# A change to a kernel

A Trainium2 kernel in raw Bass. Each change is traced through the code before it is run; then its result is given, and at the end why.

## The inputs

From the reference program:

~~~python
D_MODEL = 1024
BATCH = 1
SEQ = 256
DEPTH = 2
CTX_LEN = 256
GRID_W = 64
N_HEADS = 8
QK_NOPE = 64
QK_ROPE = 32
QK_DIM = QK_NOPE + QK_ROPE
V_DIM = 64
Q_LORA = 384
KV_LORA = 256
ROPE_BASE = 10000.0
Q_BLOCK = 128
ATTN_W = N_HEADS * V_DIM
ATTN_SCALE = QK_DIM ** -0.5
POOL_WINDOWS = (2, 4, 8, 16)
POOL_GROUPS = 4
POOL_GC = 128
POOL_W = POOL_GROUPS * POOL_GC
FFT_GROUPS = 4
FFT_GC = 128
FFT_W = FFT_GROUPS * FFT_GC
N_BRANCH = 3
OFF_Q = 0
OFF_KV = OFF_Q + Q_LORA
OFF_KR = OFF_KV + KV_LORA
OFF_POOL = OFF_KR + QK_ROPE
OFF_FFT = OFF_POOL + POOL_W
OFF_GATE = OFF_FFT + FFT_W
IN_COLS = OFF_GATE + N_BRANCH * D_MODEL
D_FF = 2816
N_EXPERTS = 8
TOP_K = 2
D_FF_EXPERT = 2816
N_DENSE = (DEPTH + 1) // 2
N_MOE = DEPTH // 2
EPS = 1e-6
kernel_name = "hybrid_mla_pool_fourier_moe_dit"
_drawn_inputs = setup_inputs
def setup_inputs(seed: int = 0) -> dict:
    key = jax.random.key(seed)
    ks = iter(jax.random.split(key, 40))
    D = D_MODEL
    def nrm(shape, scale):
        return jax.random.normal(next(ks), shape, jnp.float32) * scale
    def gain(shape):
        return 1.0 + nrm(shape, 0.02)
    return {
        'x': nrm((BATCH, SEQ, D), 1.0),
        'c': nrm((BATCH, D), 1.0),
        'ctx': nrm((BATCH, CTX_LEN, D), 1.0),
        'c_ctx': nrm((D,), 1.0),
        'w_mod': nrm((DEPTH, D, 6 * D), 0.5 * D ** -0.5),
        'b_mod': nrm((DEPTH, 6 * D), 0.02),
        'g_norm1': gain((DEPTH, D)),
        'w_in': nrm((DEPTH, D, IN_COLS), D ** -0.5),
        'b_gate': nrm((DEPTH, N_BRANCH * D), 0.02),
        'g_q': gain((DEPTH, Q_LORA)),
        'w_uq': nrm((DEPTH, Q_LORA, N_HEADS, QK_DIM), Q_LORA ** -0.5),
        'g_kv': gain((DEPTH, KV_LORA)),
        'w_ukv': nrm((DEPTH, KV_LORA, N_HEADS, QK_NOPE + V_DIM), KV_LORA ** -0.5),
        'w_pool': nrm((DEPTH, POOL_GROUPS, POOL_GC, POOL_GC), POOL_GC ** -0.5),
        's_pool': 1.0 + nrm((DEPTH, POOL_W), 0.1),
        'w_oa': nrm((DEPTH, ATTN_W, D), ATTN_W ** -0.5),
        'w_ob': nrm((DEPTH, POOL_W, D), POOL_W ** -0.5),
        'w_oc': nrm((DEPTH, FFT_W, D), FFT_W ** -0.5),
        'w_out': nrm((DEPTH, D, D), D ** -0.5),
        'g_norm2': gain((DEPTH, D)),
        'ffn_w1': nrm((N_DENSE, D, D_FF), D ** -0.5),
        'ffn_w3': nrm((N_DENSE, D, D_FF), D ** -0.5),
        'ffn_w2': nrm((N_DENSE, D_FF, D), D_FF ** -0.5),
        'moe_router': nrm((N_MOE, D, N_EXPERTS), D ** -0.5),
        'moe_bias': nrm((N_MOE, N_EXPERTS), 0.01),
        'moe_w1': nrm((N_MOE, N_EXPERTS, D, D_FF_EXPERT), D ** -0.5),
        'moe_w3': nrm((N_MOE, N_EXPERTS, D, D_FF_EXPERT), D ** -0.5),
        'moe_w2': nrm((N_MOE, N_EXPERTS, D_FF_EXPERT, D), D_FF_EXPERT ** -0.5),
        'g_final': gain((D,)),
    }
def setup_inputs(seed=0):
    import zlib
    import numpy as np
    out = dict(_drawn_inputs(seed))
    spreads = {}
    factors = {'ctx': 3.38,
     'g_norm1': 5.706,
     'b_gate': 8.0,
     'g_q': 8.0,
     'g_kv': 8.0,
     'g_norm2': 3.626,
     'moe_bias': 3.604,
     'g_final': 2.732}
    for name, (base, spread) in spreads.items():
        noise = np.random.default_rng([zlib.crc32(name.encode()), seed]).standard_normal(out[name].shape)
        drawn = base * np.exp(spread * noise) if base else spread * noise
        out[name] = __import__('jax').numpy.asarray(drawn.astype(out[name].dtype))
    for name, factor in factors.items():
        out[name] = (out[name] * factor).astype(out[name].dtype)
    return out
~~~

## The kernel

This version passes the check below. Parts that the changes do not touch are left out, as marked.

~~~python
import concourse.bass as bass
from concourse import mybir
from concourse.alu_op_type import AluOpType as ALU
ACT = mybir.ActivationFunctionType
F32 = mybir.dt.float32
F32R = mybir.dt.float32r
I32 = mybir.dt.int32
U32 = mybir.dt.uint32
AX = mybir.AxisListType.X
P = 128
D = 1024
KD = D // P
SEQ = 256
T = 2 * SEQ
DEPTH = 2
HEADS = 8
NOPE = 64
ROPE = 32
# ... lines 19 to 22 left out
KQ = Q_LORA // P
KKV = KV_LORA // P
SCALE = float(QK) ** -0.5
GROUPS = 4
PAD = 8
# ... lines 28 to 30 left out
BRANCHES = 3
FF = 2816
NF = FF // P
EXPERTS = 8
EPS = 1e-6
MODS = 6 * KD
SPLIT_BLOCKS = 16
# ... lines 38 to 44 stand in the diff
UP_FIRST = 12
DOWN = [list(range(UP_FIRST)), list(range(UP_FIRST, NF))]
USLOTS = UP_FIRST
CW = 256
CHUNKS = FF // CW
STEPS = ("ga", "gb", "w")
UNITS = len(STEPS) * CHUNKS
PAIR = 2
SLOTS = 128
MOE_UNITS = EXPERTS * UNITS + 1
# ... lines 55 to 57 left out
def split_stream():
    tiles = []
    for layer in range(DEPTH):
        tiles += [(("in", layer, j), KD) for j in range(NT)]
        tiles += [(("gate", layer, m), KD) for m in range(KD * BRANCHES)]
        tiles += [(("out", layer, j), KD) for j in range(KD)]
        if layer == 0:
            for half, ks in enumerate(DOWN):
                tiles += [((name, i), KD) for i in ks for name in ("upg", "upu")]
                tiles += [(("down", half, j), len(ks)) for j in range(KD)]
    return tiles
class Walk:
    def __init__(self):
        self.first, at, ends = {}, 0, set()
        for key, n in split_stream():
# ... lines 73 to 77 left out
        self.units = at // SPLIT_BLOCKS
# ... lines 79 to 81 left out
        self.number = {b: n + 1 for n, b in enumerate(self.marks)}
    def tile(self, *key):
        return self.number[self.first[key + ("end",)]]
    def unit(self, u):
# ... lines 86 to 99 stand in the diff
    "in_evac": NT - 1, "kr": 4, "lsq": KKV + KQ, "lss": KKV + KQ, "lvar": 2, "lstd": 2, "lrstd": 2, "lnorm": KKV + KQ,
    "fa_full": 2 * GROUPS, "fg": 2 * GROUPS, "fb_full": 2 * GROUPS, "br_c": 2 * GROUPS,
    "pads": 1, "win": sum(g + 3 for g in range(GROUPS)), "mixed": GROUPS, "pool_full": GROUPS, "br_b": GROUPS,
    "v_full": T // P, "v_sb": T // P, "qk_full": HEADS, "qk_rows": 2 * HEADS, "q_rope": 3 * HEADS,
# ... lines 104 to 110 stand in the diff
    "e_in": 16 * PASS_UNITS // STAGE, "e_hi_done": PASS_UNITS, "e_lo_done": PASS_UNITS, "e_used": PASS_UNITS,
    "et": _CHUNKS, "em": _CHUNKS, "eu": _CHUNKS + 2, "tr_full": _CHUNKS + 1, "ehT_hi": _CHUNKS + 1, "ehT_lo": _CHUNKS + 1,
# ... lines 113 to 116 left out
def load_order(walk, direct_at):
    out, seen = [], set()
    def add(item):
        if item not in seen:
            seen.add(item)
            out.append(item)
# ... lines 123 to 139 stand in the diff
            add(("d", direct_at[key]))
# ... lines 141 to 158 stand in the diff
    direct = direct_stream()
    direct_at = {key: n for n, key in enumerate(direct)}
    base = -(-nc.sbuf_base // 32) * 32
    end = nc.sbuf_usable_end
    class Region:
        def __init__(self, at):
            self.at = at
        def take(self, name, shape, dtype=F32):
            size = 4
            for n in shape[1:]:
                size *= n
            t = nc.alloc_sbuf_tensor_at(name, shape, dtype, offset=self.at)
            self.at = -(-(self.at + size) // 32) * 32
            assert self.at <= end, (name, self.at - end)
            return t
    fixed = Region(base)
    xT = fixed.take("xT", [P, KD, T])
    ones = fixed.take("ones", [P, P])
    ident = fixed.take("ident", [P, P])
    iota = fixed.take("iota", [P, P])
    before = fixed.take("before", [P, P])
    cond_in = fixed.take("cond_in", [P, KD, 2])
    cond_t = fixed.take("cond_t", [P, KD, 2])
    cond = fixed.take("cond", [P, KD, 2])
    mod = fixed.take("mod", [P, DEPTH, 2, MODS])
    b_mod = fixed.take("b_mod", [P, DEPTH, MODS])
    gains = fixed.take("gains", [P, 2 * DEPTH + 1, KD])
# ... lines 186 to 191 left out
    router = fixed.take("router", [P, KD, EXPERTS])
    r_bias = fixed.take("r_bias", [P, EXPERTS])
    stat = fixed.take("stat", [P, 4, 4])
    phase = fixed.at
    dense = Region(phase)
    stage = dense.take("stage", [P, 3, SPLIT_BLOCKS * P])
# ... lines 198 to 205 stand in the diff
    inv_n = dense.take("inv_n", [P, GROUPS, SEQ])
    free = dense.at
    mixer = Region(free)
# ... lines 209 to 213 left out
    early = Region(mixer.at)
# ... lines 215 to 225 left out
    gate = late.take("gate", [P, 2, T])
    gm = late.take("gm", [P, T])
    nr = Region(free)
    sq = nr.take("sq", [P, 2, T])
    var = nr.take("var", [P, T])
    std = nr.take("std", [P, T])
# ... lines 232 to 237 stand in the diff
    ff = Region(free)
    u_hi = ff.take("u_hi", [P, USLOTS, T], F32R)
# ... lines 240 to 252 left out
    y_hi = ex.take("y_hi", [P, D], F32R)
    y_lo = ex.take("y_lo", [P, D], F32R)
# ... lines 255 to 274 left out
    ps = [nc.alloc_psum_tensor(f"ps{b}", [P, 512], F32) for b in range(8)]
# ... lines 276 to 279 left out
    def S(name):
        if name not in sems:
            sems[name] = nc.alloc_semaphore(name)
# ... lines 283 to 290 stand in the diff
            return S("v_full"), earlier("v_full", layer) + T // P
        if kind == "head":
            return S("qk_full"), earlier("qk_full", layer) + 2 * (rest[0] + 1)
# ... lines 294 to 300 left out
    def items(layer):
        tiles = range(4) if layer == 0 else (2, 3)
        return [(h, q, SEQ if q < 2 else T) for h in range(HEADS) for q in tiles]
# ... lines 304 to 308 left out
    def nth(tag):
        return [t for t, _ in norms].index(tag)
    def x_done(tag):
        return {
# ... lines 313 to 336 stand in the diff
            if n >= DIRECT:
                s, v = direct_used(n - DIRECT)
                sp.wait_ge(s, v)
            sp.dma_start(dw[:, n % DIRECT, :, :], A["direct"][n]).then_inc(S(f"direct_in{n % DIRECT}"), 16)
        def load_split(u):
# ... lines 342 to 350 stand in the diff
            if p == 1:
                sp.wait_ge(S("x_add"), KD * (EXPERTS + 1))
            def load(v0, w, at):
                sp.wait_ge(S("e_lo_done"), passed("e_lo_done", p) + v0 + (w + 1))
                sp.dma_start(estage[:, w % STAGE, :], at).then_inc(S(f"e_in{w % STAGE}"), 16)
# ... lines 356 to 360 left out
            for v in range(EXPERTS * UNITS + 1, PASS_UNITS):
                sp.wait_ge(S("e_lo_done"), passed("e_lo_done", p) + (v + 1))
                sp.sem_inc(S(f"e_in{v % STAGE}"), 16)
        experts(0)
        sp.wait_ge(S("most_ready"), 1)
# ... lines 366 to 368 left out
        sp.wait_ge(S("out_ready"), KD)
        sp.dma_start(A["out"], o_fin[:, :, :]).then_inc(S("out_written"), 16)
        sp.wait_ge(S("out_written"), 16)
    @block.scalar
    def _(act):
        split_at = [0]
        def split_hi(upto):
            while split_at[0] < min(upto, walk.units):
                u = split_at[0]
                act.wait_ge(S(f"split_in{u % 3}"), 16 * (u // 3 + 1))
                if u >= DENSE_SPLIT:
                    act.wait_ge(S("walked"), walk.unit(u - DENSE_SPLIT))
# ... lines 381 to 383 left out
        def norm(tag, first):
            n = T - first
            for k in range(KD):
# ... lines 387 to 390 left out
                act.activation(sq[:, k % 2, 0:n], xT[:, k, first:T], ACT.Square).then_inc(S("norm_sq"), 1)
            act.wait_ge(S("norm_var"), 1 * nth(tag) + 1)
            act.activation(std[:, 0:n], var[:, 0:n], ACT.Sqrt).then_inc(S("norm_std"), 1)
            if tag == "fin":
                for k in range(KD):
                    act.wait_ge(S("norm_nt"), KD * nth("fin") + k + 1)
                    act.activation(o_fin[:, k, :], nt[:, k % 2, 0:n], ACT.Copy,
                                   scale=gains[:, 2 * DEPTH, k:k + 1]).then_inc(S("out_ready"), 1)
# ... lines 399 to 403 left out
            def hi(k):
                act.wait_ge(S("norm_hf"), 2 * KD * nth(tag) + len(parts) * (k + 1))
                act.activation(h_hi[:, k, first:T], hslot(k, n), ACT.Copy).then_inc(S("norm_hhi"), 1)
            act.wait_ge(S("norm_coef"), 2 * nth(tag) + 2)
# ... lines 408 to 418 left out
        act.wait_ge(S("cond_in"), 16)
        act.activation(cond_t[:, :, :], cond_in[:, :, :], ACT.Tanh, scale=0.5).then_inc(S("cond_t"), 1)
        for layer in range(DEPTH):
            lc = c0(layer)
            norm(f"n1_{layer}", 0)
            for j, name in enumerate(TILES):
# ... lines 425 to 430 left out
                if name.startswith("kv"):
                    dst = pkv[:, int(name[2]), a:T]
# ... lines 433 to 541 left out
        def experts(p):
# ... lines 543 to 573 left out
            with act.Fori(0, EXPERTS // PAIR) as e2:
# ... lines 575 to 577 left out
                for w in range(PAIR * UNITS):
                    x, c, kind = w // UNITS, w % UNITS // 3, STEPS[w % 3]
# ... lines 580 to 594 left out
            act.sem_inc(S("e_hi_done"), PASS_UNITS - EXPERTS * UNITS - SPLIT)
# ... lines 596 to 603 left out
    def _(dve):
# ... lines 605 to 612 left out
        def norm(tag, first):
            n = T - first
            dve.wait_ge(S("norm_ss"), KD * nth(tag) + KD)
            dve.tensor_scalar(var[:, 0:n], ps[6][:, 0:n], 1.0 / D, EPS, ALU.mult, ALU.add).then_inc(S("norm_var"), 1)
# ... lines 617 to 624 left out
            for k in range(KD):
# ... lines 626 to 630 left out
                dve.tensor_tensor(nt[:, k % 2, 0:n], xT[:, k, first:T], rstd[:, 0:n], ALU.mult).then_inc(S("norm_nt"), 1)
# ... lines 632 to 634 left out
                lo(KD - 2)
                lo(KD - 1)
# ... lines 637 to 659 stand in the diff
            lc = c0(layer)
            norm(f"n1_{layer}", 0)
            for j, name in enumerate(TILES):
# ... lines 663 to 668 stand in the diff
                        .then_inc(S("kr"), 1)
                    dve.wait_ge(S("kr"), earlier("kr", layer) + 2)
                    dve.tensor_tensor(kT[64:96, 0, :], kT[64:96, 0, :], kT[64:96, 1, :], ALU.add)\
# ... lines 672 to 680 left out
                if name == "fft2":
# ... lines 682 to 686 left out
                    for i in range(KKV + KQ):
                        s0 = 0 if i < KKV else lc
                        rows = pkv[:, i, :] if i < KKV else pq[:, i - KKV, s0:T]
                        gain = g_kv[:, layer, i:i + 1] if i < KKV else g_q[:, layer, i - KKV:i - KKV + 1]
                        if i in (0, KKV):
                            dve.wait_ge(S("lrstd"), earlier("lrstd", layer) + (1 if i == 0 else 2))
# ... lines 693 to 701 stand in the diff
                    dve.wait_ge(S("fb_full"), earlier("fb_full", layer) + n + 1)
                    if n == 0:
# ... lines 704 to 706 left out
            todo = items(layer)
# ... lines 708 to 719 left out
            def row_max(n):
                _, _, keys = todo[n]
# ... lines 722 to 726 left out
            def normalise(n):
                _, _, keys = todo[n]
# ... lines 729 to 749 left out
            for m in range(KD * BRANCHES):
# ... lines 751 to 753 left out
                dve.wait_ge(S("gate"), earlier("gate", layer) + m + 1)
# ... lines 755 to 760 left out
                else:
                    if b == 1 and j >= 1:
                        dve.wait_ge(S("y_sum"), earlier("y_sum", layer) + j)
                    dve.scalar_tensor_tensor(gm[:, 0:T - lc], gate[:, m % 2, 0:T - lc], 1.0, o, ALU.add, ALU.mult)\
                        .then_inc(S("o_used"), 1)
# ... lines 766 to 771 stand in the diff
                    .then_inc(S("y_lo"), 1)
            for j in range(KD):
                split_lo(walk.units_up_to("out", layer, j) + 1)
                dve.wait_ge(S("walked"), walk.tile("out", layer, j))
                for s in streams(layer):
                    at = s * SEQ
                    ins = dve.scalar_tensor_tensor(xT[:, j, at:at + SEQ], ps[4 + j % 2][:, at - lc:at - lc + SEQ],
                                                   mod[:, layer, s, 2 * KD + j:2 * KD + j + 1],
                                                   xT[:, j, at:at + SEQ], ALU.mult, ALU.add)
                ins.then_inc(S("x_mix"), 1)
                if layer == DEPTH - 1 and j == KD - 1:
                    dve.wait_ge(S("lo_done"), walk.units)
                    dve.sem_inc(S("e_lo_done"), STAGE)
            norm(f"n2_{layer}", lc)
            if layer == 0:
                for half, ks in enumerate(DOWN):
                    for i in ks:
# ... lines 789 to 795 left out
                        dve.wait_ge(S("walked"), walk.tile("upu", i))
                        if i >= 2:
                            dve.wait_ge(S("u_hi"), i - 1)
                        dve.scalar_tensor_tensor(fu[:, i % 2, :], fm[:, :], 0.5, ps[2 + i % 2][:, :], ALU.mult, ALU.mult)\
                            .then_inc(S("fu"), 1)
                        split_lo(walk.units_up_to("upu", i) + 2)
                        dve.wait_ge(S("u_hi"), i + 1)
                        dve.tensor_tensor(u_lo[:, i % USLOTS, :], fu[:, i % 2, :], u_hi[:, i % USLOTS, :], ALU.subtract)\
                            .then_inc(S("u_lo"), 1)
                    for j in range(KD):
                        split_lo(walk.units_up_to("down", half, j) + 1)
                        dve.wait_ge(S("walked"), walk.tile("down", half, j))
                        if half == 1:
                            dve.wait_ge(S("x_ffn"), j + 1)
                        for s in (0, 1):
                            at = s * SEQ
                            ins = dve.scalar_tensor_tensor(xT[:, j, at:at + SEQ], ps[4 + j % 2][:, at:at + SEQ],
# ... lines 813 to 818 stand in the diff
                coefs(1, 1)
        chain = [0]
# ... lines 821 to 825 left out
        for t in range(2):
# ... lines 827 to 833 left out
            dve.tensor_tensor(mask[:, t, :], rt_one[:, t, 0, :], rt_one[:, t, 1, :], ALU.add).then_inc(S("mask"), 1)
# ... lines 835 to 850 left out
        def experts(p):
# ... lines 852 to 857 left out
            def select(e, x, first=False):
                if not first:
                    dve.wait_ge(S("st_full"), passed("st_full", p) + e + x)
                for t in range(2):
                    at = posm[:, p, t, 0:1] if first else posm[:, p, t, bass.ds(e + x, 1)]
                    dve.tensor_scalar(sel[:, t, :], iota[:, :], at, None, ALU.is_equal).then_inc(S("sel"), 1)
# ... lines 864 to 872 left out
            def rows_lo(e, x):
                slot = w_slot[:, (x - 1) % 2:(x - 1) % 2 + 1]
                dve.wait_ge(S("w_slot"), passed("w_slot", p) + e + (x + 1))
                for f in range(2):
                    dve.wait_ge(S("y_hi_e"), passed("y_hi_e", p) + e * 2 + (2 * x + f + 1))
                    dve.scalar_tensor_tensor(y_lo[:, f * 512:f * 512 + 512], ps[3 + f][:, :], slot,
                                             y_hi[:, f * 512:f * 512 + 512], ALU.mult, ALU.subtract).then_inc(S("y_lo_e"), 1)
            def add_rows(e, x, k4):
                dve.wait_ge(S("sc_full"), passed("sc_full", p) + e * 4 + (4 * x + k4 + 5))
                for i in range(2):
                    kk = 2 * k4 + i
                    dve.scalar_tensor_tensor(xT[:, kk, SEQ:T], ps[5 + k4 % 2][:, i * SEQ:(i + 1) * SEQ],
                                             mod[:, 1, 1, 5 * KD + kk:5 * KD + kk + 1], xT[:, kk, SEQ:T],
                                             ALU.mult, ALU.add).then_inc(S("x_add"), 1)
# ... lines 887 to 896 left out
            with dve.Fori(0, EXPERTS // PAIR) as e2:
# ... lines 898 to 900 left out
                for w in range(PAIR * UNITS):
                    x, c, kind = w // UNITS, w % UNITS // 3, STEPS[w % 3]
# ... lines 903 to 926 left out
            dve.sem_inc(S("e_lo_done"), PASS_UNITS - EXPERTS * UNITS - SPLIT)
# ... lines 928 to 934 left out
        dve.sem_inc(S("experts_done"), 1)
# ... lines 936 to 944 stand in the diff
            def step(ins):
# ... lines 946 to 951 stand in the diff
                src = rows
                for a in range(g + 1):
                    reach = 1 << a
                    start = (2 << a) - 1
                    dst = win[:, a % 2, s0:2, :]
# ... lines 957 to 959 left out
                dst = win[:, (g + 1) % 2, s0:2, 0:SEQ]
                for s in range(s0, 2):
                    step(pool.tensor_tensor(win[:, (g + 1) % 2, s, 0:SEQ], win[:, g % 2, s, at:at + SEQ], inv_n[:, g, :], ALU.mult))
                if g == 0:
                    pool.wait_ge(S("lnorm"), earlier("lnorm", layer) + KKV + KQ)
# ... lines 965 to 970 stand in the diff
        def block_passes(out, key, k, rhs_hi, rhs_lo, first, last):
            b = at[0]
            assert walk.first[key] + k == b or k < 0
# ... lines 974 to 984 left out
        def direct_unit(key):
# ... lines 986 to 1005 stand in the diff
            for j, name in enumerate(TILES):
# ... lines 1007 to 1016 left out
                if name == "fft0":
                    for i in range(KKV + KQ):
                        s0 = 0 if i < KKV else lc
                        first, last = i in (0, KKV), i in (KKV - 1, KKV + KQ - 1)
# ... lines 1021 to 1030 stand in the diff
                if n == 0:
                    pe.wait_ge(S("in_evac"), earlier("in_evac", layer) + 5 + GROUPS)
# ... lines 1033 to 1054 left out
            slot = direct_unit(("pool", layer))
            for g in range(GROUPS):
                pe.wait_ge(S("mixed"), earlier("mixed", layer) + g + 1)
                if g < 2:
                    pe.wait_ge(S("br_c"), earlier("br_c", layer) + len(todo))
# ... lines 1060 to 1063 left out
            slot = direct_unit(("v", layer))
            pe.wait_ge(S("lnorm"), earlier("lnorm", layer) + KKV + KQ)
            pe.wait_ge(S("fg"), earlier("fg", layer) + len(todo))
# ... lines 1067 to 1075 left out
            def head(h):
                slot = direct_unit(("head", layer, h // 2))
                if h == 0:
                    pe.wait_ge(S("in_evac"), earlier("in_evac", layer) + NT - 1)
# ... lines 1080 to 1100 left out
            def turn(n):
                _, _, keys = todo_a[n]
# ... lines 1103 to 1110 left out
            def values(n):
                h, q, keys = todo_a[n]
                pe.wait_ge(S("pT"), earlier("pT", layer) + n + 1)
                if n % per == 0:
                    if h < 2:
                        pe.wait_ge(S("mods"), 4)
# ... lines 1117 to 1132 left out
            for m in range(KD * BRANCHES):
# ... lines 1134 to 1137 left out
                else:
                    pe.wait_ge(S("gate"), earlier("gate", layer) + m - 1)
                for k in range(KD):
                    block_passes(ps[m % 2][:, 0:T - lc], ("gate", layer, m), k, h_hi[:, k, lc:T], h_lo[:, k, lc:T], k == 0, k == KD - 1)
                slot = direct_unit(("proj", layer, m // 2))
# ... lines 1143 to 1145 left out
                else:
                    pe.wait_ge(S("o_used"), earlier("o_used", layer) + m - 1)
# ... lines 1148 to 1153 stand in the diff
                else:
                    pe.wait_ge(S("x_mix"), earlier("x_mix", layer) + j - 1)
                for k in range(KD):
# ... lines 1157 to 1162 stand in the diff
                    for i in ks:
                        if i < 2:
                            pe.wait_ge(S("o_used"), KD * BRANCHES)
                        else:
                            pe.wait_ge(S("fu"), i - 1)
                        for w, key in enumerate(("upg", "upu")):
                            for k in range(KD):
# ... lines 1170 to 1177 stand in the diff
                        else:
                            pe.wait_ge(S("x_ffn"), KD * half + j - 1)
                        if j == 0:
# ... lines 1181 to 1187 stand in the diff
                ins = pe.matmul(ps[7][:, t * 8:t * 8 + 8], hslot(k, SEQ)[:, t * P:(t + 1) * P], router[:, k, :], start=(k == 0), stop=(k == KD - 1))
        ins.then_inc(S("lg_full"), 1)
        pe.wait_ge(S("norm_hlo"), KD * nth("n2_1") + KD)
        for n in range(8):
# ... lines 1192 to 1194 left out
            else:
                pe.wait_ge(S("gate"), earlier("gate", 1) + KD * BRANCHES)
# ... lines 1197 to 1205 left out
        pe.matmul(ps[7][:, 48:56], ones[:, :], mask[:, 1, :], start=False, stop=True).then_inc(S("cnt_full"), 1)
        pe.wait_ge(S("htok"), 8)
        pe.wait_ge(S("most_ready"), 1)
        def experts(p):
# ... lines 1210 to 1212 left out
            else:
                pe.sem_inc(S("sc_full"), 4)
# ... lines 1215 to 1256 left out
            def down(c_, pc, c, v0, w):
                hi, lo = split_unit(v0, w)
                pe.wait_ge(S("ehT_lo"), passed("ehT_lo", p) + c_ + (pc + 2))
                for i in range(2):
                    a_hi, a_lo = ehT_hi[:, pc % 2, i, :], ehT_lo[:, pc % 2, i, :]
                    first, last = c == 0 and i == 0, c == CHUNKS - 1 and i == 1
# ... lines 1263 to 1324 left out
def _blocks(w):
    k, c = w.shape[0] // P, w.shape[1] // P
    return w.reshape(k, P, c, P).transpose(0, 2, 1, 3)
def _constants():
    import numpy as np
    t = np.arange(SEQ)
    half = ROPE // 2
# ... lines 1332 to 1335 left out
    rope = np.zeros((P, T), np.float32)
# ... lines 1337 to 1343 left out
    dft_c = np.concatenate([np.cos(a), np.sin(a)], axis=1) / np.sqrt(P)
    b = 2 * np.pi * np.outer(t, t) / SEQ
    dft_l = np.stack([np.cos(b), -np.sin(b)], axis=1) / np.sqrt(SEQ)
    dft_l = dft_l.reshape(2, P, 2, SEQ).transpose(1, 0, 2, 3)
    inv_n = np.zeros((P, GROUPS, SEQ), np.float32)
# ... lines 1349 to 1352 left out
    out = {
        "ones": np.ones((P, P)), "ident": np.eye(P), "iota": np.tile(np.arange(P), (P, 1)),
# ... lines 1355 to 1357 left out
def layout(i):
# ... lines 1359 to 1374 left out
        at = {"kv": off_kv, "q": 0, "fft": off_fft, "pool": off_pool}[name[:-1]] + g * P
        return w[:, at:at + P]
    split = []
    for key, _ in split_stream():
        kind = key[0]
# ... lines 1380 to 1387 left out
        elif kind in ("upg", "upu"):
# ... lines 1389 to 1394 left out
    split = np.concatenate(split, axis=0)
    split = split.reshape(-1, SPLIT_BLOCKS, P, P).transpose(0, 2, 1, 3).reshape(-1, P, SPLIT_BLOCKS * P)
    direct = []
# ... lines 1398 to 1406 stand in the diff
            unit[:] = v.transpose(1, 0, 2).reshape(P, DIRECT_BLOCKS, P)
        elif kind == "head":
# ... lines 1409 to 1415 left out
        else:
            for x in range(2):
                j, b = divmod(2 * key[2] + x, BRANCHES)
# ... lines 1419 to 1424 stand in the diff
    down = i["moe_w2"][0].reshape(EXPERTS, CHUNKS, 2, P, D).transpose(0, 1, 3, 2, 4).reshape(EXPERTS * CHUNKS, P, 2 * D)
    moe = np.zeros((MOE_UNITS, P, 2 * D), np.float32)
    moe[0:-1:3] = up[:, :, 0].reshape(EXPERTS * CHUNKS, P, 2 * D)
# ... lines 1428 to 1430 left out
    gains = np.concatenate([np.stack([i["g_norm1"], i["g_norm2"]], axis=1).reshape(2 * DEPTH, D), i["g_final"][None]], axis=0)
    x = np.concatenate([i["ctx"][0], i["x"][0]], axis=0)
    out = {
        "x": cols(x).transpose(0, 2, 1), "cond": cols(np.stack([i["c_ctx"], i["c"][0]], axis=0)).transpose(0, 2, 1),
        "b_mod": cols(i["b_mod"]), "gains": cols(gains), "b_gate": cols(i["b_gate"]), "s_pool": cols(i["s_pool"]),
# ... lines 1436 to 1442 stand in the diff
    import concourse.bacc as bacc
    import numpy as np
# ... lines 1445 to 1453 left out
~~~

## The check

Each version is built for the chip and then run in the instruction-level simulator with its race detector on. The run must end, and the outputs must be finite and agree with the reference within bounds. A version can fail by a data race, a semaphore race, a deadlock, NaN or inf, wrong values, a read of memory that it has not written, or a refusal by the build. The simulator fills memory that was never written with NaN and refuses most reads of bytes that still belong to an earlier tile.

## Change 1, to the kernel above

~~~diff
--- before.py
+++ after.py
@@ -38,7 +38,7 @@
 DIRECT_BLOCKS = 8
 STAGE = 6
 SPLIT = 3
-DIRECT = 4
+DIRECT = 2
 DENSE_SPLIT = 2
 TILES = ["kv0", "kv1", "kr", "q0", "q1", "q2"] + [f"fft{g}" for g in range(GROUPS)] + [f"pool{g}" for g in range(GROUPS)]
 NT = len(TILES)
@@ -86,14 +86,42 @@
         return self.number[SPLIT_BLOCKS * (u + 1) - 1]
     def units_up_to(self, *key):
         return self.first[key + ("end",)] // SPLIT_BLOCKS + 1
+EARLY_MODS = 2 * KD
+GC = 512
+GT = GC // P
+GROUP_UNITS = KD // 2
+MOD_GROUPS = [(0, g) for g in range(EARLY_MODS // GT, MODS // GT)] + [(1, g) for g in range(MODS // GT)]
+def mod_streams(layer, g):
+    return (1,) if layer == 1 and g >= 2 * KD // GT else (0, 1)
+def mod_plan():
+    plan = {("in", 0, j): 1 for j in range(12)}
+    plan |= {("gate", 0, m): 1 for m in range(2, 22)}
+    plan |= {("out", 0, j): 1 for j in range(KD)}
+    plan |= {("upu", i): 2 for i in range(UP_FIRST)}
+    plan |= {("down", 0, j): 1 for j in range(KD)}
+    plan |= {("upu", i): 1 for i in range(UP_FIRST, UP_FIRST + 8)}
+    return plan
+MOD_FLUSH = [("in", 0, NT - 1), ("gate", 0, KD * BRANCHES - 1), ("upu", NF - 1)]
+def sum_plan():
+    tiles = [key for key, _ in split_stream()]
+    plan, done, at = {}, 0, 0
+    for key in tiles:
+        at += mod_plan().get(key, 0)
+        upto = (at if key in MOD_FLUSH else at - 3) // GROUP_UNITS
+        if upto > done:
+            plan[key] = list(range(done, upto))
+            done = upto
+    assert done == len(MOD_GROUPS)
+    return plan
+def flushed(n):
+    tiles = [key for key, _ in split_stream()]
+    return sum(len(v) for key, v in sum_plan().items() if tiles.index(key) <= tiles.index(MOD_FLUSH[n]))
 def direct_stream():
-    out = [("mod", 0, j) for j in range(MODS)]
+    out = []
     for layer in range(DEPTH):
         out += [("pool", layer), ("v", layer)]
         out += [("head", layer, n) for n in range(HEADS // 2)]
         out += [("proj", layer, n) for n in range(KD * BRANCHES // 2)]
-        if layer == 0:
-            out += [("mod", 1, j) for j in range(MODS)]
     return out
 _ITEMS = HEADS * T // P
 FIRST_LAYER = {
@@ -104,7 +132,7 @@
     "s_full": _ITEMS, "max": _ITEMS, "neg_max": _ITEMS, "prob": _ITEMS, "rden": _ITEMS, "pn": _ITEMS,
     "t_full": _ITEMS, "pT": _ITEMS, "pv": _ITEMS, "br_a": HEADS,
     "gate": KD * BRANCHES, "o_full": KD * BRANCHES, "o_used": KD * BRANCHES, "y_part": KD, "y_sum": KD,
-    "y_hi": KD, "y_lo": KD, "x_mix": KD, "mods": 4,
+    "y_hi": KD, "y_lo": KD, "x_mix": KD, "mods": 6,
 }
 _CHUNKS, _GATHERS = EXPERTS * CHUNKS, EXPERTS + 1
 FIRST_PASS = {
@@ -123,17 +151,16 @@
     def tile(*key):
         for u in range(walk.first[key] // SPLIT_BLOCKS, walk.first[key + ("end",)] // SPLIT_BLOCKS + 1):
             add(("s", u))
-    def mods(layer, first, last):
-        for j in range(first, last):
-            add(("d", direct_at[("mod", layer, j)]))
-    mods(0, 0, 2 * KD)
+    plan = mod_plan()
+    groups = [0]
+    def mods(*key):
+        for _ in range(plan.get(key, 0)):
+            out.append(("g", groups[0]))
+            groups[0] += 1
     for layer in range(DEPTH):
         for j in range(NT):
             tile("in", layer, j)
-            if layer == 0:
-                mods(0, 2 * KD + 2 * j, 2 * KD + 2 * j + 2)
-        if layer == 0:
-            mods(0, 2 * KD + 2 * NT, MODS)
+            mods("in", layer, j)
         for m in range(2 * DENSE_SPLIT):
             tile("gate", layer, m)
         for key in [("pool", layer), ("v", layer)] + [("head", layer, n) for n in range(HEADS // 2)]:
@@ -141,18 +168,21 @@
         for m in range(KD * BRANCHES):
             tile("gate", layer, m)
             add(("d", direct_at[("proj", layer, m // 2)]))
+            mods("gate", layer, m)
         for j in range(KD):
             tile("out", layer, j)
+            mods("out", layer, j)
         if layer == 0:
             for half, ks in enumerate(DOWN):
                 for i in ks:
                     tile("upg", i)
                     tile("upu", i)
-                    mods(1, 2 * i, 2 * i + 2)
+                    mods("upu", i)
                 for j in range(KD):
                     tile("down", half, j)
-            mods(1, 2 * NF, MODS)
-    assert len(out) == walk.units + len(direct_at)
+                    mods("down", half, j)
+    assert groups[0] == GROUP_UNITS * len(MOD_GROUPS)
+    assert len(out) == walk.units + len(direct_at) + groups[0]
     return out
 def build(nc, A):
     walk = Walk()
@@ -198,8 +228,11 @@
     whi = dense.take("whi", [P, DENSE_SPLIT, SPLIT_BLOCKS, P], F32R)
     wlo = dense.take("wlo", [P, DENSE_SPLIT, SPLIT_BLOCKS, P], F32R)
     dw = dense.take("dw", [P, DIRECT, DIRECT_BLOCKS, P])
+    mw_a = Region(dense.at).take("mw_a", [P, EARLY_MODS // 2, KD, P])
     h_hi = dense.take("h_hi", [P, KD, T], F32R)
     h_lo = dense.take("h_lo", [P, KD, T], F32R)
+    gw = dense.take("gw", [P, 2, 2, GC])
+    acc = dense.take("acc", [P, 2, 2, GC])
     rope = dense.take("rope", [P, T])
     dft_c = dense.take("dft_c", [P, 2 * P])
     dft_l = dense.take("dft_l", [P, 2, 2, SEQ])
@@ -232,6 +265,7 @@
     rstd = nr.take("rstd", [P, T])
     nt = nr.take("nt", [P, 2, T])
     hf = nr.take("hf", [P, KD, SEQ])
+    mw_b = Region(nr.at).take("mw_b", [P, EARLY_MODS // 2, KD, P])
     lr = Region(free)
     lsq = lr.take("lsq", [P, 2, T])
     lstd = lr.take("lstd", [P, 2, T])
@@ -283,8 +317,6 @@
         return sems[name]
     def direct_used(n):
         kind, layer, *rest = direct[n]
-        if kind == "mod":
-            return S("mod_tile"), MODS * layer + rest[0] + 1
         if kind == "pool":
             return S("pool_full"), earlier("pool_full", layer) + GROUPS
         if kind == "v":
@@ -313,24 +345,35 @@
             "n1_0": (S("x_in"), 16), "n2_0": (S("x_mix"), KD), "n1_1": (S("x_ffn"), 2 * KD),
             "n2_1": (S("x_mix"), 2 * KD), "fin": None,
         }[tag]
-    CONSTS = 17
+    EARLY_CONSTS = 7
+    TABLES = 9
+    FLUSH_TILES = [EARLY_MODS, EARLY_MODS + GT * flushed(0), MODS]
     ctx_block = nc.Block()
     block = ctx_block.__enter__()
     @block.sync
     def _(sp):
         small = [
-            (cond_in, A["cond"]), (ones, A["ones"]), (b_mod, A["b_mod"]), (gains, A["gains"]),
+            (ones, A["ones"]), (b_mod, A["b_mod"]), (gains, A["gains"]),
             (b_gate, A["b_gate"]), (s_pool, A["s_pool"]), (g_q, A["g_q"]), (g_kv, A["g_kv"]),
-            (router, A["router"]), (r_bias, A["r_bias"]), (ident, A["ident"]), (iota, A["iota"]),
-            (before, A["before"]), (rope, A["rope"]), (dft_c, A["dft_c"]), (dft_l, A["dft_l"]),
-            (inv_n, A["inv_n"]),
         ]
-        assert len(small) == CONSTS
+        tables = [
+            (rope, A["rope"]), (dft_c, A["dft_c"]), (dft_l, A["dft_l"]), (inv_n, A["inv_n"]), (ident, A["ident"]),
+            (router, A["router"]), (r_bias, A["r_bias"]), (iota, A["iota"]), (before, A["before"]),
+        ]
+        assert len(small) == EARLY_CONSTS and len(tables) == TABLES
         def load_small(t, a):
             full = tuple(slice(None) for _ in t.shape)
             return sp.dma_start(t[full], a)
-        load_small(*small[0]).then_inc(S("cond_in"), 16)
+        load_small(cond_in, A["cond"]).then_inc(S("cond_in"), 16)
+        load_small(*small[0]).then_inc(S("consts"), 16)
+        def load_early_mods(q):
+            for j in range(4 * q, 4 * q + 4):
+                dst = (mw_a, mw_b)[j // (EARLY_MODS // 2)][:, j % (EARLY_MODS // 2), :, :]
+                sp.dma_start(dst, A["early"][j]).then_inc(S(f"early_in{q}"), 16)
+        load_early_mods(0)
         sp.dma_start(xT[:, :, :], A["x"]).then_inc(S("x_in"), 16)
+        for q in range(1, EARLY_MODS // 4):
+            load_early_mods(q)
         for t, a in small[1:]:
             load_small(t, a).then_inc(S("consts"), 16)
         def load_direct(n):
@@ -342,9 +385,16 @@
             if u >= 3:
                 sp.wait_ge(S("lo_done"), u - 2)
             sp.dma_start(stage[:, u % 3, :], A["split"][u]).then_inc(S(f"split_in{u % 3}"), 16)
-        for kind, n in load_order(walk, direct_at):
+        for at, (kind, n) in enumerate(load_order(walk, direct_at)):
+            if at == 3:
+                for t, a in tables:
+                    load_small(t, a).then_inc(S("tables"), 16)
             if kind == "d":
                 load_direct(n)
+            elif kind == "g":
+                if n >= 2:
+                    sp.wait_ge(S("group_used"), n - 1)
+                sp.dma_start(gw[:, n % 2, :, :], A["groups"][n]).then_inc(S(f"group_in{n % 2}"), 16)
             else:
                 load_split(n)
         def experts(p):
@@ -637,23 +687,27 @@
         def coefs(layer, i):
             for s in (0, 1):
                 at = (3 * i + 1) * KD
+                if (layer, i, s) == (1, 1, 0):
+                    dve.sem_inc(S("norm_coef"), 1)
+                    continue
                 dve.scalar_tensor_tensor(coef[:, 2 * layer + i, s, :], mod[:, layer, s, at:at + KD], 1.0,
                                          gains[:, 2 * layer + i, :], ALU.add, ALU.mult)\
                     .then_inc(S("norm_coef"), 1)
         def mods(layer, first, last):
-            dve.wait_ge(S("mod_tile"), MODS * layer + last)
             rows = ps[7][:, 0:2 * MODS].rearrange("p (j s) -> p j s", s=2)
             for s in (0, 1):
-                dve.tensor_tensor(mod[:, layer, s, first:last], rows[:, first:last, s], b_mod[:, layer, first:last],
+                upto = min(last, 2 * KD) if layer == 1 and s == 0 else last
+                dve.tensor_tensor(mod[:, layer, s, first:upto], rows[:, first:upto, s], b_mod[:, layer, first:upto],
                                   ALU.add).then_inc(S("mods"), 1)
         dve.wait_ge(S("cond_t"), 1)
         dve.scalar_tensor_tensor(cond[:, :, :], cond_t[:, :, :], 1.0, cond_in[:, :, :], ALU.add, ALU.mult)\
             .then_inc(S("cond"), 1)
         dve.wait_ge(S("cond"), 1)
         dve.tensor_scalar(cond_t[:, :, :], cond[:, :, :], 0.5, None, ALU.mult).then_inc(S("cond"), 1)
-        dve.wait_ge(S("consts"), 16 * (CONSTS - 1))
+        dve.wait_ge(S("consts"), 16 * EARLY_CONSTS)
         dve.tensor_scalar(half_b[:, :, :], b_gate[:, :, :], 0.5, None, ALU.mult).then_inc(S("half_b"), 1)
-        mods(0, 0, 2 * KD)
+        dve.wait_ge(S("mod_tile"), EARLY_MODS)
+        mods(0, 0, EARLY_MODS)
         dve.wait_ge(S("mods"), 2)
         coefs(0, 0)
         for layer in range(DEPTH):
@@ -663,6 +717,7 @@
                 split_lo(walk.units_up_to("in", layer, j) + 1)
                 if name == "kr":
                     dve.wait_ge(S("walked"), walk.tile("in", layer, j))
+                    dve.wait_ge(S("tables"), 16 * TABLES)
                     dve.tensor_tensor(kT[64:96, 0, :], ps[j % 2][64:96, :], rope[64:96, :], ALU.mult)\
                         .then_inc(S("kr"), 1)
                     dve.tensor_tensor(kT[64:96, 1, :], ps[j % 2][96:128, :], rope[96:128, :], ALU.mult)\
@@ -693,9 +748,8 @@
                         dve.scalar_tensor_tensor(rows, rows, gain, lstd[:, 0 if i < KKV else 1, s0:T], ALU.mult, ALU.mult)\
                             .then_inc(S("lnorm"), 1)
             if layer == 0:
-                mods(0, 2 * KD, MODS)
-                dve.wait_ge(S("mods"), 4)
-                coefs(0, 1)
+                dve.wait_ge(S("mod_sum"), flushed(0))
+                mods(0, FLUSH_TILES[0], FLUSH_TILES[1])
             n = 0
             for s in streams(layer):
                 for g in range(GROUPS):
@@ -766,6 +820,11 @@
                     dve.wait_ge(S("o_used"), earlier("o_used", layer) + m + 1)
                     dve.tensor_tensor(yacc[:, j, lc:T], yacc[:, j, lc:T], gm[:, 0:T - lc], ALU.add)\
                         .then_inc(S("y_part" if b == 1 else "y_sum"), 1)
+            if layer == 0:
+                dve.wait_ge(S("mod_sum"), flushed(1))
+                mods(0, FLUSH_TILES[1], FLUSH_TILES[2])
+                dve.wait_ge(S("mods"), 6)
+                coefs(0, 1)
             for j in range(KD):
                 dve.wait_ge(S("y_hi"), earlier("y_hi", layer) + j + 1)
                 dve.scalar_tensor_tensor(h_lo[:, j, lc:T], yacc[:, j, lc:T], 0.5, h_hi[:, j, lc:T], ALU.mult, ALU.subtract)\
@@ -813,6 +872,7 @@
                                                            mod[:, 0, s, 5 * KD + j:5 * KD + j + 1],
                                                            xT[:, j, at:at + SEQ], ALU.mult, ALU.add)
                         ins.then_inc(S("x_ffn"), 1)
+                dve.wait_ge(S("mod_sum"), flushed(2))
                 mods(1, 0, MODS)
                 dve.wait_ge(S("mods"), earlier("mods", 1) + 2)
                 coefs(1, 0)
@@ -936,9 +996,36 @@
         norm("fin", SEQ)
     @block.gpsimd
     def _(pool):
+        unit, acc_step = [0], [0]
+        def mod_units(key):
+            for _ in range(mod_plan().get(key, 0)):
+                u = unit[0]
+                n, quarter = divmod(u, GROUP_UNITS)
+                pool.wait_ge(S(f"group_in{u % 2}"), 16 * (u // 2 + 1))
+                if quarter == 0 and n >= 2:
+                    pool.wait_ge(S("mod_sum"), n - 1)
+                todo = mod_streams(*MOD_GROUPS[n])
+                for half in range(2):
+                    k = 2 * quarter + half
+                    if acc_step[0]:
+                        pool.wait_ge(S("acc_step"), acc_step[0])
+                    for s in todo:
+                        dst = acc[:, n % 2, s, :]
+                        if k == 0:
+                            ins = pool.tensor_scalar(dst, gw[:, u % 2, half, :], cond_t[:, k, s:s + 1], None, ALU.mult)
+                        else:
+                            ins = pool.scalar_tensor_tensor(dst, gw[:, u % 2, half, :], cond_t[:, k, s:s + 1], dst, ALU.mult, ALU.add)
+                    ins.then_inc(S("acc_step"), 1)
+                    acc_step[0] += 1
+                pool.wait_ge(S("acc_step"), acc_step[0])
+                pool.sem_inc(S("group_used"), 1)
+                unit[0] += 1
+        pool.wait_ge(S("cond"), 2)
         for layer in range(DEPTH):
             s0 = streams(layer)[0]
             lc = c0(layer)
+            for j in range(NT):
+                mod_units(("in", layer, j))
             pool.wait_ge(S("norm_hlo"), KD * nth(f"n1_{layer}") + KD)
             pool.memset(pool_in[:, :, :, :], 0.0).then_inc(S("pads"), 1)
             n = [0]
@@ -946,6 +1033,7 @@
                 n[0] += 1
                 ins.then_inc(S("win"), 1)
                 pool.wait_ge(S("win"), earlier("win", layer) + n[0])
+            pool.wait_ge(S("tables"), 16 * TABLES)
             for g in range(GROUPS):
                 pool.wait_ge(S("in_evac"), earlier("in_evac", layer) + 5 + GROUPS + g + 1)
                 rows = pool_in[:, g, s0:2, :]
@@ -965,6 +1053,10 @@
                 pool.tensor_tensor(mixed[:, 0, g, lc:T].rearrange("p (s t) -> p s t", t=SEQ), dst, rows[:, :, PAD:PAD + SEQ], ALU.subtract)\
                     .then_inc(S("mixed"), 1)
                 pool.wait_ge(S("mixed"), earlier("mixed", layer) + g + 1)
+            if layer == 0:
+                for key, _ in split_stream():
+                    if key[0] != "in":
+                        mod_units(key)
     @block.tensor
     def _(pe):
         at = [0]
@@ -986,20 +1078,32 @@
             n = direct_at[key]
             pe.wait_ge(S(f"direct_in{n % DIRECT}"), 16 * (n // DIRECT + 1))
             return n % DIRECT
-        def mod_tiles(layer, first, last):
-            for j in range(first, last):
-                slot = direct_unit(("mod", layer, j))
+        def early_mods():
+            for j in range(EARLY_MODS):
+                if j % 4 == 0:
+                    pe.wait_ge(S(f"early_in{j // 4}"), 16 * 4)
+                w = (mw_a, mw_b)[j // (EARLY_MODS // 2)]
                 for k in range(KD):
-                    ins = pe.matmul(ps[7][:, 2 * j:2 * j + 2], dw[:, slot, k, :], cond_t[:, k, :], start=(k == 0), stop=(k == KD - 1))
+                    ins = pe.matmul(ps[7][:, 2 * j:2 * j + 2], w[:, j % (EARLY_MODS // 2), k, :], cond_t[:, k, :], start=(k == 0), stop=(k == KD - 1))
                 ins.then_inc(S("mod_tile"), 1)
+        def mod_sums(*key):
+            for n in sum_plan().get(key, []):
+                layer, g = MOD_GROUPS[n]
+                pe.wait_ge(S("group_used"), GROUP_UNITS * (n + 1))
+                pe.wait_ge(S("mods"), 2 if n < flushed(0) else 4 if n < flushed(1) else 6)
+                for t in range(GT):
+                    for s in mod_streams(layer, g):
+                        at = 2 * (GT * g + t) + s
+                        ins = pe.matmul(ps[7][:, at:at + 1], acc[:, n % 2, s, t * P:(t + 1) * P], ones[:, 0:1], start=True, stop=True)
+                ins.then_inc(S("mod_sum"), 1)
         def norm(tag, first):
             for k in range(KD):
                 pe.wait_ge(S("norm_sq"), KD * nth(tag) + k + 1)
                 pe.matmul(ps[6][:, 0:T - first], ones[:, :], sq[:, k % 2, 0:T - first], start=(k == 0), stop=(k == KD - 1))\
                     .then_inc(S("norm_ss"), 1)
         pe.wait_ge(S("cond"), 2)
-        mod_tiles(0, 0, 2 * KD)
-        pe.wait_ge(S("consts"), 16 * (CONSTS - 1))
+        early_mods()
+        pe.wait_ge(S("consts"), 16 * EARLY_CONSTS)
         for layer in range(DEPTH):
             lc = c0(layer)
             norm(f"n1_{layer}", 0)
@@ -1021,10 +1125,9 @@
                         pe.wait_ge(S("lsq"), earlier("lsq", layer) + i + 1)
                         pe.matmul(ps[6 if i < KKV else 2][:, s0:T], ones[:, :], lsq[:, i % 2, s0:T], start=first, stop=last)\
                             .then_inc(S("lss"), 1)
-                if layer == 0:
-                    mod_tiles(0, 2 * KD + 2 * j, 2 * KD + 2 * j + 2)
+                mod_sums("in", layer, j)
             if layer == 0:
-                mod_tiles(0, 2 * KD + 2 * NT, MODS)
+                pe.wait_ge(S("tables"), 16 * TABLES)
             todo = [(s, g) for s in streams(layer) for g in range(GROUPS)]
             def channels(n):
                 s, g = todo[n]
@@ -1148,6 +1251,7 @@
                 for k in range(KB):
                     ins = pe.matmul(ps[2 + m % 2][:, 0:T - lc], dw[:, slot, 4 * (m % 2) + k, :], br[:, b, k, lc:T], start=(k == 0), stop=(k == KB - 1))
                 ins.then_inc(S("o_full"), 1)
+                mod_sums("gate", layer, m)
             for j in range(KD):
                 if j < 2:
                     pe.wait_ge(S("pT"), earlier("pT", layer) + len(todo_a))
@@ -1157,6 +1261,7 @@
                     if j == 0:
                         pe.wait_ge(S("y_lo"), earlier("y_lo", layer) + k + 1)
                     block_passes(ps[4 + j % 2][:, 0:T - lc], ("out", layer, j), k, h_hi[:, k, lc:T], h_lo[:, k, lc:T], k == 0, k == KD - 1)
+                mod_sums("out", layer, j)
             norm(f"n2_{layer}", lc)
             if layer == 0:
                 for half, ks in enumerate(DOWN):
@@ -1170,8 +1275,7 @@
                                 if i == 0 and w == 0:
                                     pe.wait_ge(S("norm_hlo"), KD * nth("n2_0") + k + 1)
                                 block_passes(ps[2 * w + i % 2][:, :], (key, i), k, h_hi[:, k, :], h_lo[:, k, :], k == 0, k == KD - 1)
-                        if 2 * i < MODS:
-                            mod_tiles(1, 2 * i, 2 * i + 2)
+                        mod_sums("upu", i)
                     for j in range(KD):
                         if half == 0 and j < 2:
                             pe.wait_ge(S("x_mix"), KD)
@@ -1181,7 +1285,7 @@
                             pe.wait_ge(S("u_lo"), ks[-1] + 1)
                         for n, i in enumerate(ks):
                             block_passes(ps[4 + j % 2][:, :], ("down", half, j), n, u_hi[:, i % USLOTS, :], u_lo[:, i % USLOTS, :], n == 0, n == len(ks) - 1)
-                mod_tiles(1, 2 * NF, MODS)
+                        mod_sums("down", half, j)
         pe.wait_ge(S("norm_hhi"), KD * nth("n2_1") + KD)
         for t in range(2):
             for k in range(KD):
@@ -1398,9 +1502,7 @@
     for key in direct_stream():
         kind, layer = key[0], key[1]
         unit = np.zeros((P, DIRECT_BLOCKS, P), np.float32)
-        if kind == "mod":
-            unit[:] = _blocks(i["w_mod"][layer][:, key[2] * P:(key[2] + 1) * P])[:, 0].transpose(1, 0, 2)
-        elif kind == "pool":
+        if kind == "pool":
             unit[:, 0:GROUPS] = i["w_pool"][layer].transpose(1, 0, 2)
         elif kind == "v":
             v = i["w_ukv"][layer][:, :, NOPE:].reshape(KKV, P, HEADS * VD)
@@ -1419,6 +1521,12 @@
                 w = i[("w_oa", "w_ob", "w_oc")[b]][layer]
                 unit[:, 4 * x:4 * x + 4] = _blocks(w[:, j * P:(j + 1) * P])[:, 0].transpose(1, 0, 2)
         direct.append(unit)
+    early = np.stack([_blocks(i["w_mod"][0][:, j * P:(j + 1) * P])[:, 0].transpose(1, 0, 2) for j in range(EARLY_MODS)])
+    groups = []
+    for layer, g in MOD_GROUPS:
+        w = i["w_mod"][layer][:, g * GC:(g + 1) * GC].reshape(GROUP_UNITS, 2, P, GC)
+        groups.append(w.transpose(0, 2, 1, 3))
+    groups = np.concatenate(groups)
     up = np.stack([i["moe_w1"][0], i["moe_w3"][0]], axis=0)
     up = up.reshape(2, EXPERTS, 2, 4, P, CHUNKS, CW).transpose(1, 5, 2, 4, 3, 0, 6)
     up = up.reshape(EXPERTS, CHUNKS, 2, P, 4 * 2 * CW)
@@ -1436,7 +1544,7 @@
         "g_q": cols(i["g_q"]), "g_kv": cols(i["g_kv"]),
         "router": i["moe_router"][0].reshape(KD, P, EXPERTS).transpose(1, 0, 2),
         "r_bias": np.broadcast_to(i["moe_bias"][0], (P, EXPERTS)),
-        "split": split, "direct": np.stack(direct), "moe": moe,
+        "split": split, "direct": np.stack(direct), "early": early, "groups": groups, "moe": moe,
     }
     return {k: np.ascontiguousarray(v) for k, v in out.items()} | _constants()
 def kernel(**inputs):
~~~

### Trace

1. Hunks in order.
 - `DIRECT` 4→2, so `dw` and `direct_in` shrink.
 - `mod_plan`, `sum_plan`, `MOD_GROUPS` and `flushed` are new. The mod tiles leave `direct_stream`.
 - `mods` goes from 4 to 6 per first layer, and `load_order` gains "g" items.
 - New SBUF: `mw_a` laid over `h_hi`/`h_lo`, `mw_b` after `hf`, and `gw`, `acc`.
 - Constants split into `consts` (7) and `tables` (9). New semaphores: `tables`, `early_in`, `group_in`, `group_used`, `acc_step`, `mod_sum`.
 - DVE: `coefs` skips (1,1,0) with a `sem_inc`, `mods` is clipped, and there are three flush points.
 - Pool: multiply-accumulate into `acc`. PE: `early_mods` and `mod_sums` into ps[7].
 - Host: arrays `early` and `groups`.

2. Counts. The plan gives 12+20+8+24+8+8 = 80 units. Layer 0 has g=4..11 (8 groups) and layer 1 has 12, so 20 groups × 4 = 80. The flushes give 12//4=3, 32//4=8 and 80//4=20. `FLUSH_TILES` = [16, 28, 48], which matches groups 0-2 (tiles 16..27) and 3-7 (28..47). Both asserts hold.

3. Arithmetic. `groups` reshapes rows to (4, 2, 128, 512), so row = 256·quarter + 128·half + p, and `k = 2*quarter+half` selects the same `cond_t[:, k, s]`. The PE multiplies an `acc` slice, transposed, by `ones[:, 0:1]`, which sums over partitions into column 2·tile+s. `start=True` clears bits, not data, so finished columns survive, as the Trainium skill's PSUM page states. The values agree with the reference product.

4. Stream 0 in layer 1: is an unwritten value read? Groups with g≥4 do only s=1, and `mods` clips s=0 at 16 tiles. coef(1,0) for s=0 needs columns 8..15, which are written. coef(1,1) for s=0 is skipped, and the norm `n2_1` starts at `lc`, which leaves stream 0 out. The expert add reads only `mod[:, 1, 1, ...]`.

5. Can the `sem_inc` on `norm_coef` meet a wait early? DVE issues coef(1,0) s=0 (→5), s=1 (→6), then the increment with no wait before it. The PSUM page warns that a sequencer increment does not show completion, so value 6 could arrive while s=1 is in flight. The ACT norm for `n1_1` waits for 2·2+2 = 6. Before that wait, ACT has waited `norm_var` ≥ 3. The DVE instruction that raises it is issued after both coefs calls on a strict FIFO queue, so all increments and the coef write precede ACT's wait. `n2_1` waits for 8, the whole total. The suspicion is closed by `act.wait_ge(S("norm_var"), 1 * nth(tag) + 1)`.

6. Overlays. `mw_a` is 8·8·128·4 = 32 KiB, exactly `h_hi` + `h_lo` (16 KiB each), so it does not reach `gw`. ACT writes `h_hi` after `norm_coef`, which follows `mods`, which follows `mod_tile` ≥ 16. `mw_b` starts behind `hf`. Mixer writers over it follow `walked` or `norm_hlo`, and PE gets there only after `early_mods`. Each `early_in{q}` is waited at the full 64.

7. Group ring. The load of unit n waits `group_used` ≥ n-1, so unit n-2 is finished. Pool waits `acc_step` before raising `group_used` by `sem_inc`, so that increment does signal completion. Group n's first write waits `mod_sum` ≥ n-1, so the sum of n-2 has read `acc[:, n % 2]`. Each `acc` update waits for the previous step. The two-slot semaphores `group_in0/1` carry one load in flight each.

8. ps[7]. Groups 0-2 wait `mods` 2, 3-7 wait 4, and 8-19 wait 6. DVE flushes at `mod_sum` 3, 8 and 20. Attention's use for h<2 waits 4. The next sum falls at gate m=8 (12+7-3=16), after earlier projections have needed the branches; their wait lines are left out. Layer 1 overwrites columns only after 6. No collision shows.

9. Deadlock of SP against Pool and PE. In general group n is summed at the tile where the count reaches 4n+7, and SP can stall on unit 4n+10, at count 4n+11, after loading that tile.
 - Inputs: n=0 sums at j=6; SP stalls at unit 10, j=10. PE at j=6 needs only earlier tiles.
 - Ffn: n=10 sums at upu 3, and SP stalls at upu 5 with tiles through 5 loaded. DVE's `+ 2` at upu 3 reaches unit 28, tile 5, which is loaded.
 - Gate flush: group 9 starts at unit 36 and needs `mod_sum` 8, given at gate 23. Group 8 sums at out j=6 and needs `mods` 6, which follows that flush.
 - End: n=18 at upu 18, n=19 at the flush of upu 21, Pool needing only `mod_sum` 18.

10. Do the pads stall the inputs? `pads` now comes after Pool's 12 input units. Unit 11 needs unit 9 used, and group 2 needs `mod_sum` 1 from PE j=6. The pool tiles start at j=10, so no cycle.

11. `DIRECT` = 2. head0's load waits `pool_full`, whose own weights are already loaded; proj1 waits head3 and proj2 waits o_full of m=1. Gate tiles 0..3 are loaded beforehand. DVE at m=2 may want tiles 4-5, loaded with no need of later output. This closes.

12. Constants. `ones`, `b_mod`, gains: waited at 112. `rope` on DVE, `inv_n` on Pool, and dft/`ident`/router on PE each follow a wait of 144. ACT's readers are partly left out.

13. Space and legality. `dw` loses 8 KiB; `gw` and `acc` add 16, so `free` moves up by 8 KiB; the total cannot be formed. Pool's `scalar_tensor_tensor` touches SBUF only. The Trainium skill does not say whether the builder takes that form on Pool.

14. Forecast. No fault is certain. The riskiest new access is the coef read past the bare `sem_inc`, closed by the `norm_var` wait. Remaining doubt is space, the Pool instruction, and hidden lines. The version is expected to pass.

Verdict before the run: it passes the check (chance of passing: 77 in 100).

### Result

The version was refused by the build.

~~~text
ValueError: I-7062: Engine Pool is invalid for TensorScalarPtr instruction. Must be DVE. A scalar_tensor_tensor runs only on the Vector engine (DVE), and the compiler refuses the program. Use nc.vector.scalar_tensor_tensor
  line 1558, in kernel: build(nc, aps)
  line 997, in build: @block.gpsimd
  line 1028, in _: mod_units(("in", layer, j))
  line 1017, in mod_units: ins = pool.scalar_tensor_tensor(dst, gw[:, u % 2, half, :], cond_t[:, k, s:s + 1], dst, ALU.mult, ALU.add)
~~~

## Trying a fix

The build rejects `scalar_tensor_tensor` on Pool: the error names instruction I-7062, a `TensorScalarPtr`, and requires DVE. Line 1017 in `mod_units` is the call that the change added; step 13 of the trace raised it only as a doubt. For unit 0, half 0, `k` is 0 and Pool's `tensor_scalar` is issued; half 1 has `k` = 1 and reaches the refused call. A repair must keep the sum on Pool, so each later term becomes a `tensor_scalar` product in a new 2 KiB tile and a `tensor_tensor` add, every step waited through `acc_step`. No other printed Pool line uses the refused form. As a precaution for the race check, the bare `sem_inc` on `norm_coef` in `coefs` gets a wait for 6, since nothing orders it after the coefficient instruction issued just before it.

~~~diff
--- before.py
+++ after.py
@@ -234,4 +234,5 @@
     gw = dense.take("gw", [P, 2, 2, GC])
     acc = dense.take("acc", [P, 2, 2, GC])
+    acc_term = dense.take("acc_term", [P, GC])
     rope = dense.take("rope", [P, T])
     dft_c = dense.take("dft_c", [P, 2 * P])
@@ -689,4 +690,5 @@
                 at = (3 * i + 1) * KD
                 if (layer, i, s) == (1, 1, 0):
+                    dve.wait_ge(S("norm_coef"), 6)
                     dve.sem_inc(S("norm_coef"), 1)
                     continue
@@ -998,4 +1000,8 @@
     def _(pool):
         unit, acc_step = [0], [0]
+        def acc_do(ins):
+            ins.then_inc(S("acc_step"), 1)
+            acc_step[0] += 1
+            pool.wait_ge(S("acc_step"), acc_step[0])
         def mod_units(key):
             for _ in range(mod_plan().get(key, 0)):
@@ -1008,15 +1014,11 @@
                 for half in range(2):
                     k = 2 * quarter + half
-                    if acc_step[0]:
-                        pool.wait_ge(S("acc_step"), acc_step[0])
                     for s in todo:
                         dst = acc[:, n % 2, s, :]
                         if k == 0:
-                            ins = pool.tensor_scalar(dst, gw[:, u % 2, half, :], cond_t[:, k, s:s + 1], None, ALU.mult)
+                            acc_do(pool.tensor_scalar(dst, gw[:, u % 2, half, :], cond_t[:, k, s:s + 1], None, ALU.mult))
                         else:
-                            ins = pool.scalar_tensor_tensor(dst, gw[:, u % 2, half, :], cond_t[:, k, s:s + 1], dst, ALU.mult, ALU.add)
-                    ins.then_inc(S("acc_step"), 1)
-                    acc_step[0] += 1
-                pool.wait_ge(S("acc_step"), acc_step[0])
+                            acc_do(pool.tensor_scalar(acc_term[:, :], gw[:, u % 2, half, :], cond_t[:, k, s:s + 1], None, ALU.mult))
+                            acc_do(pool.tensor_tensor(dst, dst, acc_term[:, :], ALU.add))
                 pool.sem_inc(S("group_used"), 1)
                 unit[0] += 1
~~~

The build had already accepted Pool's `tensor_scalar` for `k` = 0, and Pool already runs `tensor_tensor`. Each product lands before its add, and each add before `acc_term` is reused. `acc_step` ends at 12 · 30 + 8 · 15 = 480, and `group_used` still rises only after the last wait. All allocations had succeeded before the refusal, but 2 KiB more may overrun a left-out region. Faults hidden behind the refused build are the other risk; a pass is still more likely. Chance of passing: 73 in 100.

The patched version was refused by the build.

~~~text
AssertionError: SBUF tensor win_90 at offset=225440 size=4352 overflows SBUF (229792 > 229376)
  line 1560, in kernel: build(nc, aps)
  line 252, in build: win = mixer.take("win", [P, 2, 2, PW])
  line 200, in take: t = nc.alloc_sbuf_tensor_at(name, shape, dtype, offset=self.at)
~~~

### A second try, on top of the first

The first patch fell short on space. The Pool refusal is gone, but its `acc_term` does not fit. By `take`, that tile holds 2048 bytes, and with 4 added and rounding to 32 it moved later tiles by 2080. `win` therefore starts at 225440 and ends at 225440 + 4352 = 229792, which is 416 past 229376. Without `acc_term` it ended at 227712, leaving 1664. The repair must keep the two-step sum within that. A [P, P] tile moves later tiles by 544 bytes, so `win` ends at 228256. In half 0 the terms go through it in four column pieces. After half 0 of a unit, `gw[:, u % 2, 0, :]` is dead until `group_used` permits its reload, so half 1 uses it as its term at full width.

~~~diff
--- before.py
+++ after.py
@@ -234,5 +234,5 @@
     gw = dense.take("gw", [P, 2, 2, GC])
     acc = dense.take("acc", [P, 2, 2, GC])
-    acc_term = dense.take("acc_term", [P, GC])
+    acc_term = dense.take("acc_term", [P, P])
     rope = dense.take("rope", [P, T])
     dft_c = dense.take("dft_c", [P, 2 * P])
@@ -1019,6 +1019,10 @@
                             acc_do(pool.tensor_scalar(dst, gw[:, u % 2, half, :], cond_t[:, k, s:s + 1], None, ALU.mult))
                         else:
-                            acc_do(pool.tensor_scalar(acc_term[:, :], gw[:, u % 2, half, :], cond_t[:, k, s:s + 1], None, ALU.mult))
-                            acc_do(pool.tensor_tensor(dst, dst, acc_term[:, :], ALU.add))
+                            wide = GC if half else P
+                            term = gw[:, u % 2, 0, :] if half else acc_term[:, :]
+                            for col in range(0, GC, wide):
+                                part = acc[:, n % 2, s, col:col + wide]
+                                acc_do(pool.tensor_scalar(term, gw[:, u % 2, half, col:col + wide], cond_t[:, k, s:s + 1], None, ALU.mult))
+                                acc_do(pool.tensor_tensor(part, part, term, ALU.add))
                 pool.sem_inc(S("group_used"), 1)
                 unit[0] += 1
~~~

The product and sum for every column are unchanged, and half 0 has been read for all streams before half 1 overwrites it. `win` now has 1120 bytes to spare. Left-out tiles after `win` may have less, but only 544 bytes are added to a layout that fitted before. `acc_step` ends at 32 · 33 = 1056. The version has still never reached the simulator, so a race or deadlock of the original change may yet show. Chance of passing: 71 in 100.

The patched version passed the check.

The run confirms that the two-step sum builds, fits and gives right values in the check; it was not run on a chip. The patch cures the fault on Pool. It gives up the fused form and 512 bytes, and makes the two streams' updates wait in turn. The second try misreads `take`: the 4 in `size = 4` is the bytes of an element and is multiplied, not added. The [P, GC] tile therefore moved later tiles by 2048 bytes, not 2080. Without it `win` ended at 227744 and left 1632, not at 227712 with 1664. The [P, P] tile moves later tiles by 512 bytes, not 544, and the end at 228256 with 1120 to spare is right. The first try's "must keep the sum on Pool" is too strong: the message names DVE as an engine for the form. The wait for `norm_coef` was never tested alone.

## Why change 1 failed

The rule that decides the case comes from the builder's message: `scalar_tensor_tensor` is an instruction form of the Vector engine alone, whatever memory its operands lie in. Before the change no printed Pool line issued that form, and the mod products were matmuls on the PE, so nothing asked it of Pool.

On a chip. The build refuses this version, so no program exists and nothing reaches a chip.

The trace in hindsight. Step 13 named the Pool instruction as a doubt and tested only where its operands lie. Step 14 kept it as a remaining doubt and still forecast a pass at 77. Its "No fault is certain" is false, since the build refuses the form every time, and the riskiest new line was this call, not the coef read.

The printed code gave a hint. Every printed `scalar_tensor_tensor` of the kernel before the change is issued by `dve`, while its printed Pool compute lines use `memset` and `tensor_tensor`. The new form runs at k = 1 to 7 of every group, so a refusal would be certain on every build. That is a hint and not proof; the rule itself is the builder's.

Recounting steps 2, 6 and 9 gives the same numbers: 80 units, flushes 3, 8 and 20, 32 KiB for `mw_a`. Step 13's other doubt, space, is settled for the change as written: the layout fitted, since the refusal came after the allocations. The first try then showed how little was left at `win`.

The patched version passed with these counts in place. It also waits before the bare `sem_inc` that step 5 discussed, so its pass does not show whether step 5 was right to leave that increment unguarded.

To carry over. When a change moves arithmetic to Pool, check each instruction form for that engine as well as its operands' memory: `scalar_tensor_tensor` is accepted on the Vector engine only, by this build's message. A split into two plain steps needs room for its term: use a buffer that is dead by then, as half 1 does with `gw[:, u % 2, 0, :]`, or add a term tile and count its bytes against the fullest region.
